# A change to a kernel

A Trainium2 kernel in raw Bass. Each change is traced through the code before it is run; then its result is given, and at the end why.

## The inputs

From the reference program:

~~~python
D_MODEL = 1024
BATCH = 1
SEQ = 256
DEPTH = 2
D_MIX = D_MODEL
GROUP_W = D_MIX // 4
ROPE_THETA = 500000.0
NORM_EPS = 1e-6
Q_BLOCK = 128
NEG = -1e30
FORCE = 1e4
F32 = jnp.float32
MLA_HEADS = 4
MLA_NOPE = 64
MLA_ROPE = 32
MLA_V = GROUP_W // MLA_HEADS
MLA_Q_RANK = 192
MLA_KV_RANK = 128
NSA_HEADS = 4
NSA_HD = GROUP_W // NSA_HEADS
NSA_ROT = NSA_HD // 4
CMP_STRIDE = 16
CMP_LEN = 2 * CMP_STRIDE
SEL_LEN = 64
SEL_TOPN = 16
WINDOW = 512
LRU_W = GROUP_W
LRU_BLOCKS = 4
LRU_BW = LRU_W // LRU_BLOCKS
LRU_C = 8.0
CONV_W = 4
SSD_HEADS = 4
SSD_HD = GROUP_W // SSD_HEADS
SSD_GROUPS = 2
SSD_STATE = 128
SSD_CHUNK = 128
SSD_DI = SSD_HEADS * SSD_HD
SSD_XBC = SSD_DI + 2 * SSD_GROUPS * SSD_STATE
MLA_COLS = MLA_Q_RANK + MLA_KV_RANK + MLA_ROPE
NSA_COLS = NSA_HEADS * NSA_HD + 6 * NSA_HD + 3 * NSA_HEADS
LRU_COLS = 2 * LRU_W
SSD_COLS = SSD_DI + SSD_XBC + SSD_HEADS
IN_COLS = MLA_COLS + NSA_COLS + LRU_COLS + SSD_COLS
D_FF = 3584
N_EXPERTS = 8
TOP_K = 2
~~~

The reference program's inputs, by name, type and shape:

~~~text
x: float32 [1, 256, 1024]
positions: int32 [256]
norm_mix: float32 [2, 1024]
w_in: float32 [2, 1024, 2544]
mla_q_norm: float32 [2, 192]
mla_w_uq: float32 [2, 192, 384]
mla_kv_norm: float32 [2, 128]
mla_w_ukv: float32 [2, 128, 512]
nsa_cmp_pe: float32 [2, 2, 32, 64]
nsa_w_cmp: float32 [2, 2, 2048, 64]
lru_conv_w: float32 [2, 4, 256]
lru_conv_b: float32 [2, 256]
lru_w_gate: float32 [2, 2, 4, 64, 64]
lru_b_gate: float32 [2, 2, 256]
lru_lambda: float32 [2, 256]
ssd_conv_w: float32 [2, 4, 768]
ssd_conv_b: float32 [2, 768]
ssd_dt_bias: float32 [2, 4]
ssd_a_log: float32 [2, 4]
ssd_d: float32 [2, 4]
group_norm: float32 [2, 4, 256]
w_out: float32 [2, 1024, 1024]
norm_ffn: float32 [2, 1024]
ffn_w_gate: float32 [1, 1024, 3584]
ffn_w_up: float32 [1, 1024, 3584]
ffn_w_down: float32 [1, 3584, 1024]
moe_router: float32 [1, 1024, 8]
moe_w_gate: float32 [1, 8, 1024, 3584]
moe_w_up: float32 [1, 8, 1024, 3584]
moe_w_down: float32 [1, 8, 3584, 1024]
norm_final: float32 [1024]
~~~

## The kernel

This version passes the check below. Parts that the changes do not touch are left out, as marked.

~~~python
from contextlib import ExitStack
import numpy as np
import concourse.bass as bass
from concourse import mybir
F32 = mybir.dt.float32
F32R = mybir.dt.float32r
I32 = mybir.dt.int32
U32 = mybir.dt.uint32
ALU = mybir.AluOpType
ACT = mybir.ActivationFunctionType
AX = mybir.AxisListType
P = 128
# ... lines 13 to 15 left out
MLA_H, NOPE, ROPE, QR, KVR = 4, 64, 32, 192, 128
QK = NOPE + ROPE
HD, NROT, NH = 64, 16, 4
CSTRIDE, CLEN = 16, 32
SSD_H, SSD_G = 4, 2
GW = 256
RING = 7
SLOT = 2048
FC = 512
SPLIT = 3
RW = 64
W_OUT_ORDER = (0, 3, 2, 1)
def trunk(nc, x, positions, norm_mix, w_in, mla_q_norm, mla_w_uq, mla_kv_norm, mla_w_ukv, nsa_cmp_pe,
# ... lines 29 to 32 left out
    S = x.shape[1]
    L = norm_mix.shape[0]
    TB = S // P
# ... lines 36 to 39 left out
    NE = moe_w_gate.shape[1]
    NC = S // CSTRIDE - 1
    O_NSA = QR + KVR + ROPE
# ... lines 43 to 51 left out
    UT = O_LRU + SSD_H
# ... lines 53 to 59 left out
    with ctx:
        def sb(name, shape, dt=F32):
            return ctx.enter_context(nc.sbuf_tensor(name, shape, dt))
        def sem(name):
            return ctx.enter_context(nc.semaphore(name))
        ring = sb("ring", [P, RING, SLOT])
        ident = sb("ident", [P, P])
# ... lines 67 to 83 left out
        ssd_par = sb("ssd_par", [P, L, 3, SSD_H])
        neg_a = sb("neg_a", [P, L, SSD_H])
# ... lines 86 to 108 left out
        def take(*shape):
            n = int(np.prod(shape))
            at = used[0]
            used[0] += n
            assert used[0] <= WORK, used
            v = work[:, at:at + n]
            if len(shape) > 1:
                names = " ".join("abcd"[:len(shape)])
                v = v.rearrange(f"p ({names}) -> p {names}", **dict(zip("bcd", shape[1:])))
            return v
# ... lines 119 to 145 left out
        utok = take(TB, UT)
        assert used[0] <= split_at
        def at(start, *shape):
            used[0] = start
            return take(*shape)
        mix_bufs = []
        for l in range(L):
            i0 = (BASE_MIX[l] + 7) % SPLIT
            b1, b2 = (split_at + SLOT * i for i in (i0, SPLIT + i0))
            b3, b4, b5, b6 = (split_at + SLOT * (SPLIT * j + (i0 + i) % SPLIT) for j in range(2) for i in (1, 2))
            mix_bufs.append((
# ... lines 157 to 163 stand in the diff
        junk = take(2, 256)
        vtok_at = used[0]
        cqn = take(TB, QR)
        ckvn = take(TB, KVR)
        vtok = at(vtok_at, TB, MLA_H, HD + 1)
        used[0] = vtok_at + TB * (QR + KVR)
        rt = take(4, TB * 4 * 16)
        gates = take(TB, 3 * NH)
        dts = take(6, TB, SSD_H)
        ot = take(GW)
        assert used[0] <= in_scratch
# ... lines 175 to 180 stand in the diff
                return prob[:, n % 2, 0, 0:P].rearrange("p (h k) -> p h k", h=4)[:, :, 0:NC]
            return prob[:, n % 2, :, 0:(tb + 1) * P]
        assert used[0] <= dense_end
        used[0] = dense_end
        zs = take(TB, GW)
# ... lines 186 to 226 left out
        sel = take(TB, NE)
# ... lines 228 to 243 left out
        banks = [ctx.enter_context(nc.psum_tensor(f"bank{i}", [P, 512], F32)) for i in range(8)]
# ... lines 245 to 250 left out
        for_dve, dve_took = sem("for_dve"), sem("dve_took")
        for_act, act_took = sem("for_act"), sem("act_took")
        lam_args, lam_logs, half_b_ready = sem("lam_args"), sem("lam_logs"), sem("half_b_ready")
        rope_args, trig_ready = sem("rope_args"), sem("trig_ready")
        ms_ready, rstd_ready = sem("ms_ready"), sem("rstd_ready")
        hn_ready, proj_done = sem("hn_ready"), sem("proj_done")
        yT_hi_ready, yT_lo_ready = sem("yT_hi_ready"), sem("yT_lo_ready")
# ... lines 258 to 263 stand in the diff
        ym_ready = sem("ym_ready")
        o_ready, yn_ready, yT_ready = sem("o_ready"), sem("yn_ready"), sem("yT_ready")
        lru_conv, ssd_conv = sem("lru_conv"), sem("ssd_conv")
        lru_vec, lru_act, ssd_vec, ssd_act = sem("lru_vec"), sem("lru_act"), sem("ssd_vec"), sem("ssd_act")
        hi_ready, lo_ready, units_used = sem("hi_ready"), sem("lo_ready"), sem("units_used")
        hT_hi_ready, ident_ready = sem("hT_hi_ready"), sem("ident_ready")
# ... lines 270 to 306 left out
        AJ = [(br, tb) for br in ("mla", "sel", "win", "cmp") for tb in range(TB)]
        KV0 = O_NSA + NH * HD
# ... lines 309 to 314 left out
        AT = {key: 2 * i for i, key in enumerate(FFN_ORDER)}
# ... lines 316 to 327 left out
        mark = {}
        block = ctx.enter_context(nc.Block())
        @block.tensor
        def _(pe):
            gave = [0, 0]
            def bank(who):
                k = gave[who]
                gave[who] += 1
                if k >= 4:
                    pe.wait_ge((dve_took, act_took)[who], k - 3)
                elif who == 1 and k == 3:
                    pe.wait_ge(par_taken, 1)
                return banks[4 * who + k % 4]
            given = [0, 0]
            def give(mm, who):
                given[who] += 1
                s = (for_dve, for_act)[who]
                filled_by[who].append((s, given[who]))
                mm.then_inc(s, 1)
# ... lines 347 to 391 left out
            def ffn(n, base, x_hi, x_lo, u0, s0, more=None, first=False):
                def project(bank0, c, h, at):
                    if first and bank0 == 0 and c == 0:
                        pe.wait_ge(x0_lo, h + 1)
                    for low in (False, True):
                        w = parts_of(u0, base, at, low).rearrange("p (k n) -> p k n", k=4)
                        for i in range(n):
                            for k in range(4):
                                t = slice(i * P, (i + 1) * P)
                                if n == TB and bank0 == 0 and c == 0 and i == 0 and k % 2 == 0 and not low:
                                    pe.wait_ge(dve_took, mark["raw", 1] + 2 * h + k // 2 + 1)
# ... lines 403 to 458 left out
            for l in range(L):
# ... lines 460 to 462 left out
                (qtok, kcat, xb, xbc, qT, kT, nqT, kswT, kcT, ckv, nacs, cvals, cin, xtok, xdt, dec1, kvT2,
                 dec0) = mix_bufs[l]
                def by_token(p, n, first):
                    b = [bank(1), bank(1)]
                    for h in range(2):
                        for low in (False, True):
                            w = parts_of(p, p, h, low).rearrange("p (k n) -> p k n", k=4)
                            for tb in range(TB):
                                t = slice(tb * P, (tb + 1) * P)
                                for k in range(4):
                                    if first and tb == 0 and k % 2 == 0 and not low:
                                        pe.wait_ge(dve_took, mark["raw", 2 * l] + 2 * h + k // 2 + 1)
                                    mm = products3(b[tb][:, 0:n], hT_hi[:, 4 * h + k, t], hT_lo[:, 4 * h + k, t],
                                                   w[:, k, 0:n], h == 0 and k == 0, h == 1 and k == 3, low)
                                if h == 1 and low and tb == 0:
                                    give(mm, 1)
                        mm.then_inc(units_used, 1)
                    filled_by[1].append((units_used, p + 2))
                def by_channel(p, who, z=False, between=None):
                    b = [bank(who) for _ in range(4)]
                    for h in range(2):
                        if h == 1 and between is not None:
                            between()
                        for low in (False, True):
                            w = parts_of(p, p, h, low).rearrange("p (k n) -> p k n", k=4)
                            for i in range(4):
                                for k in range(4):
                                    start, stop = h == 0 and k == 0, h == 1 and k == 3
                                    if z and i >= 2:
                                        t = slice((i - 2) * P, (i - 1) * P)
# ... lines 493 to 500 left out
                                if h == 1 and low and i < 3:
                                    give(mm, who)
                        mm.then_inc(units_used, 1)
                    filled_by[who].append((units_used, p + 2))
                def turn_latents():
                    pe.wait_ge(cn_ready, l + 1)
                    b = bank(0)
                    for i in range(2):
                        for tb in range(TB):
                            mm = pe.transpose(b[0:96, (2 * i + tb) * P:(2 * i + tb + 1) * P],
                                              cqn[:, tb, i * 96:(i + 1) * 96], ident[:, :])
                    give(mm, 0)
                    b = bank(0)
                    for tb in range(TB):
                        mm = pe.transpose(b[:, tb * P:(tb + 1) * P], ckvn[:, tb, :], ident[:, :])
                    give(mm, 0)
                    mark["latT", l] = gave[0]
                def up_project():
                    pe.wait_ge(dve_took, mark["latT", l])
                    pe.wait_ge(mixw_in, 96 * (l + 1))
                    for tb in range(TB):
                        b = bank(1)
# ... lines 523 to 525 left out
                        give(mm, 1)
                        b = bank(1)
                        give(pe.matmul(b[:, :], ckvT[:, tb * P:(tb + 1) * P], w_ukv[:, :], start=True, stop=True), 1)
                    mark["qkv", l] = gave[1]
                by_token(p, UA, True)
                by_token(p + 2, UB + SSD_H, False)
                mark["u", l] = gave[1]
                pe.wait_ge(rdiag_ready, l + 1)
                b = bank(1)
                for tb in range(TB):
                    mm = pe.matmul(b[:, tb * P:(tb + 1) * P], ones[:, :], rdiag[:, tb, :], start=True, stop=True)
                give(mm, 1)
                mark["rrow", l] = gave[1]
                by_channel(p + 4, 0)
                by_channel(p + 6, 1, between=turn_latents)
                mark["D", l] = gave[1]
# ... lines 542 to 555 stand in the diff
                        v = utok[:, tb, KV0 + c * HD:KV0 + (c + 1) * HD]
                        t = slice(c * S + tb * P, c * S + (tb + 1) * P)
                        pe.transpose(b[0:HD, t], v, ident[:, :])
                        mm = pe.matmul(b[HD:P, t], v, ident[:, :], start=True, stop=True)
                give(mm, 1)
                b = bank(1)
                for i in range(2):
                    for tb in range(TB):
                        mm = pe.transpose(b[0:HD, i * S + tb * P:i * S + (tb + 1) * P],
                                          utok[:, tb, KV0 + (2 + 2 * i) * HD:KV0 + (3 + 2 * i) * HD], ident[:, :])
                give(mm, 1)
                mark["nsa", l] = gave[1]
                pe.wait_ge(qk_roped, l + 1)
                for src in (qtok, kcat):
                    for hp in range(2):
                        b = bank(1)
                        for i in range(2):
                            for tb in range(TB):
                                mm = pe.transpose(b[0:QK, (2 * i + tb) * P:(2 * i + tb + 1) * P],
                                                  src[:, tb, 2 * hp + i, :], ident[:, :])
                        give(mm, 1)
                pe.wait_ge(act_took, gave[1])
                def keep_busy(b, times):
                    for _ in range(times):
                        pe.matmul(b[:, 0:2 * P], ident[:, :], cbias[:, :], start=True, stop=True)
                def scores(n):
                    br, tb = AJ[n]
                    t0, t1 = tb * P, (tb + 1) * P
# ... lines 584 to 602 stand in the diff
                    pe.wait_ge(exp_ready, 8 * l + n + 1)
                    nb = 1 if br == "cmp" else tb + 1
                    if br == "cmp":
                        pe.wait_ge(masked, 2 * l + tb + 1)
                    for g in range(nb):
                        b = bank(1)
                        if br == "cmp":
                            give(pe.transpose(b[:, 0:P], prob[:, n % 2, 0, 0:P], ident[:, :]), 1)
                            continue
                        for i in range(4):
                            h, kb = divmod(4 * g + i, nb)
                            mm = pe.transpose(b[:, i * P:(i + 1) * P],
                                              prob[:, n % 2, h, kb * P:(kb + 1) * P], ident[:, :])
                        give(mm, 1)
                    mark["probT", l, n] = gave[1]
                def products(n):
                    br, tb = AJ[n]
                    if br == "cmp":
                        pe.wait_ge(dve_took, mark["cmp", l])
                    if n == 0:
                        b_cmp = bank(0)
                        pe.wait_ge(sum_cols, 3 * l + 1)
                    if br in ("sel", "win"):
                        pe.wait_ge(sum_cols, 3 * l + 3)
                    b = bank(0)
                    if n == 0:
                        compress(b_cmp)
                    if n == 6:
                        keep_busy(b, 3)
                    pe.wait_ge(act_took, mark["probT", l, n])
                    nb = tb + 1
                    if br == "cmp":
                        mm = pe.matmul(b[:, 0:GW], probT[:, n % 2, 0:P], cvals.rearrange("p h d -> p (h d)"),
                                       start=True, stop=True)
                        nb = 0
                    for h in range(4):
                        for kb in range(nb):
                            i = h * nb + kb
                            v = {"mla": vtok[:, kb, h, :],
                                 "sel": utok[:, kb, KV0 + 3 * HD:KV0 + 4 * HD + 1],
                                 "win": utok[:, kb, KV0 + 5 * HD:KV0 + 6 * HD + 1]}[br]
                            mm = pe.matmul(b[:, h * (HD + 1):(h + 1) * (HD + 1)], probT[:, n % 2, i * P:(i + 1) * P], v,
                                           start=(kb == 0), stop=(kb == nb - 1))
                    give(mm, 0)
                    mark["pv", l, n] = gave[0]
                def compress(b):
                    pe.wait_ge(cin_ready, l + 1)
                    for c in range(2):
                        for j in range(CLEN // 2):
                            mm = pe.matmul(b[0:NC, c * HD:(c + 1) * HD], cin[:, j, c, :], w_cmp[:, j, c * HD:(c + 1) * HD],
                                           start=(j == 0), stop=(j == CLEN // 2 - 1))
                    give(mm, 0)
                    mark["ckv", l] = given[0]
                def turn_keys():
                    pe.wait_ge(dve_took, mark["ckv", l])
                    b = bank(0)
                    pe.transpose(b[0:HD, 0:NC], ckv[0:NC, 0:HD], ident[0:NC, 0:NC])
                    pe.wait_ge(spread_ready, 1)
                    give(pe.matmul(b[:, HD:2 * HD], spread[0:NC, :, :].rearrange("p h k -> p (h k)"),
                                   ckv[0:NC, HD:2 * HD], start=True, stop=True), 0)
                    mark["cmp", l] = gave[0]
                def lru_gates():
                    pe.wait_ge(lru_conv, l + 1)
                    pe.wait_ge(misc_in, 16 * N_MISC)
                    for g in range(2):
                        b = bank(1)
                        for i in range(2):
                            mm = pe.matmul(b[:, i * S:(i + 1) * S], lru_w[:, l, g, i, :], xb[:, i, :], start=True,
                                           stop=True)
                        give(mm, 1)
                    mark["lgate", l] = gave[1]
                def ssd_sums():
                    b = bank(0)
                    pe.wait_ge(ssd_act, 3 * l + 2)
                    for tb in range(TB):
                        for i in range(2):
                            mm = pe.transpose(b[:, tb * GW + i * P:tb * GW + (i + 1) * P],
                                              xbc[:, i, tb * P:(tb + 1) * P], ident[:, :])
                    give(mm, 0)
# ... lines 682 to 705 left out
                def ssd_products():
                    pe.wait_ge(dve_took, mark["cb", l])
# ... lines 708 to 735 left out
                def project_output(i):
                    if i == 0:
                        pe.wait_ge(act_took, gave[1])
# ... lines 739 to 782 left out
                pe.wait_ge(act_took, gave[1])
                if l > 0:
                    pe.wait_ge(dve_took, gave[0])
# ... lines 786 to 897 left out
        def _(sp):
# ... lines 899 to 976 left out
            for half in range(2):
                cols = slice(half * 512, (half + 1) * 512)
# ... lines 979 to 982 left out
        def _(pool):
# ... lines 984 to 998 left out
            link(pool.memset(ident[:, :], 0.0))
            pool.affine_select(out=ident[:, :], in_=ident[:, :], compare_op=ALU.not_equal, fill=1.0, base=0,
# ... lines 1001 to 1021 left out
            for tb in range(TB):
                for m, fill in ((cmask, 0.0), (cmbias, NEG)):
                    link(pool.affine_select(out=m[:, tb, :], in_=m[:, tb, :], compare_op=ALU.is_ge, fill=fill,
                                            base=tb * P - (CLEN - 1), pattern=[[-CSTRIDE, NC]],
# ... lines 1026 to 1030 left out
            def roots(n, i=0, last=True):
                c0 = 4 * sets[0] + i
                sets[0] += last
                sets[1] += n
                pool.wait_ge(ms_ready, sets[1])
                link(pool.tensor_scalar(stat[:, c0:c0 + n], stat[:, c0:c0 + n], EPS, None, ALU.add))
# ... lines 1037 to 1042 stand in the diff
                    for i, src in enumerate((ssd_dt_bias, ssd_a_log, ssd_d)):
                        pool.dma_start(ssd_par[:, :, i, :], src[:, :].partition_broadcast(P)).then_inc(misc_in, 16)
                    pool.wait_ge(lru_w_zero, 1)
                    for odd in range(2):
                        o = odd * 64
                        pool.dma_start(lru_w[o:o + 64, :, :, :, o:o + 64].rearrange("i l g k j -> i (l g k) j"),
# ... lines 1049 to 1054 left out
                        .then_inc(late_in, 16)
                    pool.dma_start(gfin[:, :], norm_final[:].partition_broadcast(P)).then_inc(late_in, 16)
                roots(4)
                pool.wait_ge(*filled_by[0][mark["latT", l] - 1])
                pool.memset(vtok[:, :, :, HD:HD + 1], 1.0).then_inc(sum_cols, 1)
                pool.wait_ge(gate_th, l + 1)
# ... lines 1061 to 1066 stand in the diff
                if l == 0:
                    pool.wait_ge(*filled_by[0][mark["cmp", 0] - 1])
                    mixer_weights(1)
                roots(1, 0, False)
                roots(1, 1)
            for tb in range(TB):
# ... lines 1073 to 1099 left out
        def _(act):
# ... lines 1101 to 1106 left out
            def filled():
                b = banks[4 + took[0] % 4]
                act.wait_ge(*filled_by[1][took[0]])
                took[0] += 1
                return b
# ... lines 1112 to 1122 left out
            def split(p, dmas=1, n=512):
# ... lines 1124 to 1128 left out
                act.activation(dst[:, :, 0:n], slot_k(p)[:, :, 0:n], ACT.Copy).then_inc(hi_ready, 1)
            def split_turned(norm, groups=range(4)):
                l, which = divmod(norm, 2)
                c0 = PR["ffn" if which else "mix"]
                for g in groups:
                    n = mark["raw", norm] + g
                    act.wait_ge(*filled_by[0][n])
                    for k in range(2):
                        hi = act.activation(hT_hi[:, 2 * g + k, :], banks[n % 4][:, k * S:(k + 1) * S], ACT.Copy,
                                            scale=par[:, l, c0 + 2 * g + k:c0 + 2 * g + k + 1])
                    hi.then_inc(hT_hi_ready, 1)
            def ffn(n, base, u0, s0, fill0, filled0, ahead, more=None):
                landed = [0] * RING
                def split(at):
# ... lines 1143 to 1148 left out
                    act.activation(w_hi[:, (base + at) % SPLIT, :], ring[:, i, :], ACT.Copy).then_inc(hi_ready, 1)
                def turned(c):
                    for i in range(n):
                        v = (c * n + i) % 2
                        act.wait_ge(hidT_done, s0 + (c * n + i + 1))
                        act.activation(hidT_hi[:, v, :], banks[2 + v][:, :], ACT.Copy).then_inc(hidT_hi_ready, 1)
# ... lines 1155 to 1179 left out
            for l in range(L):
                p = BASE_MIX[l]
                (qtok, kcat, xb, xbc, qT, kT, nqT, kswT, kcT, ckv, nacs, cvals, cin, xtok, xdt, dec1, kvT2,
                 dec0) = mix_bufs[l]
                if l == 0:
                    act.wait_ge(dve_took, 1)
# ... lines 1186 to 1198 left out
                split(p + 2, 2, UB + SSD_H)
# ... lines 1200 to 1207 left out
                for unit, n in ((0, UA), (1, UB + SSD_H)):
                    split(p + 3 + 2 * unit, 1 if unit else 2, 512 if unit else UB + SSD_H)
                    split(p + 4 + 2 * unit)
                    for tb in range(TB):
                        b = filled()
                        act.activation(utok[:, tb, unit * UA:unit * UA + n], b[:, 0:n], ACT.Copy,
                                       scale=rstd[:, 20 * l + tb:20 * l + tb + 1])\
                            .then_inc(act_took, 1)
                b = filled()
                act.activation(rrow[:, :], b[:, 0:S], ACT.Copy).then_inc(act_took, 1)
                act.wait_ge(act_took, took[0])
                for tb in range(TB):
                    mean_square(5 * l + 1, tb, utok[:, tb, 0:QR], QR, junk[:, 0, 0:QR])
                    mean_square(5 * l + 1, 2 + tb, utok[:, tb, QR:QR + KVR], KVR, junk[:, 1, 0:KVR])
                act.activation(gates[:, :, :], utok[:, :, O_LRU - 3 * NH:O_LRU], ACT.Tanh, scale=0.5)\
# ... lines 1223 to 1232 left out
                for i in range(4):
                    b = filled()
                    act.activation(xraw[:, i, 3:3 + S], b[:, 0:S], ACT.Copy).then_inc(act_took, 1)
                for tb in range(TB):
                    b = filled()
                    act.activation(qtok[:, tb, :, :], b[:, 0:MLA_H * QK].rearrange("p (h d) -> p h d", h=MLA_H),
                                   ACT.Copy).then_inc(act_took, 1)
# ... lines 1240 to 1249 stand in the diff
                b = filled()
                act.activation(kswT[0:HD, :, :], b[0:HD, :].rearrange("p (c t) -> p c t", c=2), ACT.Copy)\
                    .then_inc(act_took, 1)
                for dst in (qT, kT):
                    for hp in range(2):
                        b = filled()
                        act.activation(dst[0:QK, 2 * hp:2 * hp + 2, :],
                                       b[0:QK, :].rearrange("p (h t) -> p h t", h=2), ACT.Copy)\
                            .then_inc(act_took, 1)
                def exps(n):
                    br, tb = AJ[n]
                    act.wait_ge(dve_took, mark["scores", l, n])
                    for h in range(4):
                        p_ = prob_of(n)[:, h, :]
                        if br == "cmp":
# ... lines 1265 to 1269 left out
                def turned_probs(n):
                    br, tb = AJ[n]
                    if n >= 2:
                        act.wait_ge(*filled_by[0][mark["pv", l, n - 2] - 1])
                    for i in range(1 if br == "cmp" else tb + 1):
                        b = filled()
                        w = P if br == "cmp" else 512
                        act.activation(probT[:, n % 2, i * 512:i * 512 + w], b[:, 0:w], ACT.Copy)\
                            .then_inc(act_took, 1)
                for n in range(len(AJ) + 1):
# ... lines 1280 to 1283 left out
                    if n < len(AJ):
# ... lines 1285 to 1287 left out
                    if n == 0:
                        if l == 0:
                            act.wait_ge(half_b_ready, 1)
                        for g in range(2):
                            b = filled()
# ... lines 1293 to 1295 left out
                            e.then_inc(act_took, 1)
# ... lines 1297 to 1303 left out
                    if n == 2:
                        act.wait_ge(ssd_conv, l + 1)
                        act.activation(xbc[:, :, :], xbc[:, :, :], ACT.Silu)
                        act.activation(zs[:, :, :], zs[:, :, :], ACT.Silu).then_inc(ssd_act, 1)
                    if n == 4:
                        act.wait_ge(dve_took, mark["pv", l, 1])
                        for tb in range(TB):
                            mean_square(5 * l + 2, tb, oa[:, tb, :], GW, junk[:, 0, :])
                        act.wait_ge(dve_took, mark["dec", l])
                        act.activation(dec0[:, :, :], dec0[:, :, :], ACT.Exp)
                        act.activation(dec1[:, :, :], dec1[:, :, :], ACT.Exp).then_inc(ssd_act, 1)
                    if n == 6:
                        act.wait_ge(rstd_ready, 8 * l + 4)
                        for tb in range(TB):
                            r0 = 4 * (5 * l + 2) + tb
                            e = act.activation(yn[:, 0, tb, :], oa[:, tb, :], ACT.Copy, scale=rstd[:, r0:r0 + 1])
# ... lines 1320 to 1323 left out
                    if n == 7:
                        act.wait_ge(dve_took, mark["yT", l, 0])
                        act.activation(yT_hi[:, 0:2, :], yT[:, 0:2, :], ACT.Copy).then_inc(yT_hi_ready, 1)
                    if n == 8:
                        act.wait_ge(dve_took, mark["yT", l, 2])
                        act.activation(yT_hi[:, 2:4, :], yT[:, 2:4, :], ACT.Copy).then_inc(yT_hi_ready, 1)
# ... lines 1330 to 1332 left out
                        act.wait_ge(dve_took, mark["lsq", l])
# ... lines 1334 to 1338 left out
                act.activation(yT_hi[:, 4:6, :], yT[:, 4:6, :], ACT.Copy).then_inc(yT_hi_ready, 1)
                split(p + 12)
                split(p + 13)
                act.wait_ge(dve_took, mark["yT", l, 1])
                act.activation(yT_hi[:, 6:8, :], yT[:, 6:8, :], ACT.Copy).then_inc(yT_hi_ready, 1)
# ... lines 1344 to 1379 left out
            def split_tokens(jobs_before, u_read=None):
# ... lines 1381 to 1383 left out
                act.activation(xT_hi[:, :, :], xg[:, :, :], ACT.Copy).then_inc(xT_hi_ready, 1)
            for h in range(2):
                act.wait_ge(xg0_took, h + 1)
                act.activation(xT_hi[:, 4 * h:4 * h + 4, :], xg[:, 4 * h:4 * h + 4, :], ACT.Copy).then_inc(x0_hi, 1)
            act.wait_ge(x0_hi, 2)
            act.activation(flag2[:, :], ones[:, 0:1], ACT.Copy).then_inc(xT_hi_ready, 1)
# ... lines 1390 to 1422 left out
        def _(dve):
# ... lines 1424 to 1443 left out
            def filled():
                b = banks[took[0] % 4]
                dve.wait_ge(*filled_by[0][took[0]])
                took[0] += 1
                return b
            def take_bank(ins):
                ins.then_inc(dve_took, 1)
                dve.wait_ge(dve_took, took[0])
            def empty_bank(ins):
                ins.then_inc(dve_took, 1)
# ... lines 1454 to 1488 left out
            def split_turned(norm, groups=range(4)):
                l, which = divmod(norm, 2)
                c0 = PR["ffn" if which else "mix"]
# ... lines 1492 to 1574 left out
            for l in range(L):
# ... lines 1576 to 1629 left out
                dve.wait_ge(act_took, mark["u", l])
# ... lines 1631 to 1638 left out
                for tb in range(TB):
                    dve.tensor_scalar(cqn[:, tb, :], utok[:, tb, 0:QR], rstd[:, r0 + tb:r0 + tb + 1], None, ALU.mult)
                    ins = dve.tensor_scalar(ckvn[:, tb, :], utok[:, tb, QR:QR + KVR],
# ... lines 1642 to 1644 left out
                dve.wait_ge(act_took, mark["rrow", l])
                for i in range(4):
                    b = filled()
                    empty_bank(dve.tensor_tensor(lraw[:, i, 3:3 + S], b[:, 0:S], rrow[:, :], ALU.mult))
                cosn, sinn = trig[:, 1, :, 0:16:2], trig[:, 0, :, 0:16:2]
                def rope_nsa(c0, n, step):
                    v = utok[:, :, c0:c0 + n * step].rearrange("p t (h d) -> p t h d", h=n)
# ... lines 1652 to 1654 left out
                step(rope_nsa(O_NSA, NH, HD))
                b = filled()
# ... lines 1657 to 1659 left out
                b = filled()
# ... lines 1661 to 1664 left out
                v = utok[:, :, QR + KVR:QR + KVR + ROPE]
# ... lines 1666 to 1681 left out
                dve.wait_ge(act_took, mark["D", l])
                dve.wait_ge(dve_took, took[0])
                tell(conv(xb, lraw, "lcw", "lcb", 2, 0, 2), "lru_conv", lru_conv)
                link(dve.tensor_tensor(xraw[:, 0:4, 3:3 + S], xraw[:, 0:4, 3:3 + S],
                                       rrow.unsqueeze(1).broadcast_to([P, 4, S]), ALU.mult))
                step(conv(xbc, xraw, "scw", "scb", 6, 0, 3))
                dve.wait_ge(act_took, mark["qkv", l])
                sh = [P, TB, MLA_H, ROPE // 2]
                v = qtok[:, :, :, NOPE:QK]
                step(rope((v[:, :, :, 0:16], v[:, :, :, 16:32]), trig[:, 1, :, :].unsqueeze(2).broadcast_to(sh),
                          trig[:, 0, :, :].unsqueeze(2).broadcast_to(sh), sh))
                kpe = utok[:, :, QR + KVR:QR + KVR + ROPE].unsqueeze(2).broadcast_to([P, TB, MLA_H, ROPE])
                tell(dve.tensor_copy(kcat[:, :, :, NOPE:QK], kpe), "qk_roped", qk_roped)
                for i in range(2):
                    b = filled()
                    empty_bank(dve.tensor_tensor(xraw[:, 4 + i, 3:3 + S], b[:, 0:S], rrow[:, :], ALU.mult))
                for tb in range(TB):
                    b = filled()
                    empty_bank(dve.tensor_scalar(zs[:, tb, :], b[:, 0:GW], rstd[:, 20 * l + tb:20 * l + tb + 1], None,
                                                 ALU.mult))
                step(conv(xbc, xraw, "scw", "scb", 6, 3, 4))
                dve.wait_ge(act_took, mark["nsa", l])
                for half in range(2):
                    r = slice(half * HD, (half + 1) * HD)
                    at = half * (CLEN // 2)
                    src = kvT2[r, :, at:at + 16 * NC].rearrange("p c (n j) -> p j c n", j=16)
                    pos = pe_t[r, l, :, :].rearrange("p c j -> p j c").unsqueeze(3)\
                        .broadcast_to([HD, CLEN // 2, 2, NC])
                    ins = dve.tensor_tensor(cin[r, :, :, :], src, pos, ALU.add)
                tell(ins, "cin", cin_ready)
                dve.wait_ge(gate_th, l + 1)
                step(dve.tensor_scalar(gates[:, :, :], gates[:, :, :], 0.5, 0.5, ALU.mult, ALU.add))
                def score_rows(n):
                    br, tb = AJ[n]
# ... lines 1716 to 1728 stand in the diff
                def mask_cmp(n):
                    tb = AJ[n][1]
                    dve.wait_ge(exp_ready, 8 * l + n + 1)
                    tell(dve.tensor_tensor(prob_of(n), prob_of(n),
                                           cmask[:, tb:tb + 1, :].broadcast_to([P, 4, NC]), ALU.mult),
                         "masked", masked)
                weighed = {}
                def weights_of(n, sums):
                    br, tb = AJ[n]
                    weighed[n] = step(dve.reciprocal(coef[:, n, :], sums))
                    if br != "mla":
                        i = ("cmp", "sel", "win").index(br)
                        after(weighed[n])
                        weighed[n] = step(dve.tensor_tensor(coef[:, n, :], coef[:, n, :],
                                                            gates[:, tb, i:i + 3 * NH - 2:3], ALU.mult))
                def outputs(n):
                    br, tb = AJ[n]
                    b = filled()
                    w = HD if br == "cmp" else HD + 1
                    heads = b[:, 0:4 * w].rearrange("p (h d) -> p h d", h=4)
                    if br != "cmp":
                        weights_of(n, heads[:, :, HD])
                    after(weighed[n])
                    c = coef[:, n, :].unsqueeze(2).broadcast_to([P, 4, HD])
                    dst = {"mla": oa[:, tb, :], "sel": ob[:, tb, :]}.get(br, ot[:, :])
                    out_ins = dve.tensor_tensor(dst.rearrange("p (h d) -> p h d", h=4),
                                                heads[:, :, 0:HD], c, ALU.mult)
                    if br in ("win", "cmp"):
# ... lines 1757 to 1759 left out
                    if br in ("win", "cmp"):
                        ins = dve.tensor_tensor(ob[:, tb, :], ob[:, tb, :], ot[:, :], ALU.add)
                        if n == len(AJ) - 1:
# ... lines 1763 to 1765 left out
                def turned_output(grp):
                    b = filled()
# ... lines 1768 to 1778 left out
                for n in range(len(AJ) + 2):
                    if n >= 2 and AJ[n - 2][0] == "cmp":
                        dve.wait_ge(exp_ready, 8 * l + n - 1)
                        weights_of(n - 2, rsum[:, n - 2, :])
                    if n < len(AJ):
                        score_rows(n)
                    if n == 4:
                        b = filled()
                        empty_bank(dve.tensor_copy(xtok[:, :, :], b[:, :].rearrange("p (t c) -> p t c", t=TB)))
                        b = filled()
                        take_bank(dve.tensor_scalar(nacs[:, :, :], b[:, 0:TB * SSD_H].rearrange("p (t h) -> p t h", t=TB),
                                                    -1.0, None, ALU.mult))
                        for hp in range(2):
                            b = filled()
                            for i in range(2):
                                h = 2 * hp + i
                                dve.scalar_tensor_tensor(out=dec0[:, h, :], in0=b[:, i * S:(i + 1) * S],
                                                         scalar=nacs[:, 0, h:h + 1], in1=dbound[:, :],
                                                         op0=ALU.add, op1=ALU.min)
                                ins = dve.scalar_tensor_tensor(out=dec1[:, h, :], in0=b[:, i * S + P:(i + 1) * S],
                                                               scalar=nacs[:, 1, h:h + 1], in1=dbound[:, 0:P],
                                                               op0=ALU.add, op1=ALU.min)
                            empty_bank(ins)
                        for tb in range(TB):
                            step(dve.tensor_tensor(xdt[:, tb, :].rearrange("p (h d) -> p h d", h=SSD_H),
                                                   xtok[:, tb, :].rearrange("p (h d) -> p h d", h=SSD_H),
                                                   dts[:, 4, tb, :].unsqueeze(2).broadcast_to([P, SSD_H, HD]), ALU.mult))
                    if n == 2:
                        b = filled()
# ... lines 1808 to 1826 left out
                    if n == 1:
                        dve.wait_ge(act_took, mark["lgate", l])
# ... lines 1829 to 1854 left out
                    if n == 6:
# ... lines 1856 to 1874 left out
                        dve.wait_ge(dve_took, took[0])
# ... lines 1876 to 1952 left out
            c0 = 4 * (5 * (L - 1) + 4)
# ... lines 1954 to 1966 left out
            signal(dve.tensor_tensor(sel[:, :, :], hot[:, 0, :, :], hot[:, 1, :, :], ALU.add), "sel", sel_ready)
# ... lines 1968 to 2155 left out
~~~

## The check

Each version is built for the chip and then run in the instruction-level simulator with its race detector on. The run must end, and the outputs must be finite and agree with the reference within bounds. A version can fail by a data race, a semaphore race, a deadlock, NaN or inf, wrong values, a read of memory that it has not written, or a refusal by the build. The simulator fills memory that was never written with NaN and refuses most reads of bytes that still belong to an earlier tile.

## Change 1, to the kernel above

~~~diff
--- before.py
+++ after.py
@@ -157,7 +157,7 @@
                 at(b1, TB, MLA_H, QK), take(TB, MLA_H, QK),
                 at(b2, 2, S), take(6, S),
                 at(b3, MLA_H, S), take(MLA_H, S),
-                at(b4, NH, S), take(2, S), take(NC), take(2 * HD), take(TB, SSD_H), take(4, HD),
+                at(b4, NH // 2, S), take(2, S), take(NC), take(2 * HD), take(TB, SSD_H), take(4, HD),
                 at(b5, CLEN // 2, 2, NC), take(TB, GW), take(TB, GW), take(SSD_H, P), at(used[0] - SSD_H * P, 2, S),
                 at(b6, SSD_H, S)))
         used[0] = split_end
@@ -175,6 +175,11 @@
         used[0] = in_scratch
         prob = take(2, 4, S)
         probT = take(2, 8 * P)
+        def heads_of(n):
+            br, tb = AJ[n]
+            if br == "mla":
+                return [[0, 1, 2, 3]] if tb == 0 else [[0, 1], [2, 3]]
+            return [[0, 2], [1, 3]]
         def prob_of(n):
             br, tb = AJ[n]
             if br == "cmp":
@@ -258,6 +263,7 @@
         spread_ready = sem("spread_ready")
         sum_cols = sem("sum_cols")
         half_made, last_sums = sem("half_made"), sem("last_sums")
+        keys_in = sem("keys_in")
         cn_ready = sem("cn_ready")
         qk_roped, nsa_roped, cin_ready, gate_th = sem("qk_roped"), sem("nsa_roped"), sem("cin_ready"), sem("gate_th")
         exp_ready, masked = sem("exp_ready"), sem("masked")
@@ -542,14 +548,13 @@
                 by_channel(p + 8, 0, z=True, between=up_project)
                 p += 10
                 pe.wait_ge(nsa_roped, l + 1)
+                b = bank(1)
                 for hp in range(2):
-                    b = bank(1)
-                    for i in range(2):
-                        c0 = O_NSA + (2 * hp + i) * HD
-                        for tb in range(TB):
-                            mm = pe.transpose(b[0:HD, (2 * i + tb) * P:(2 * i + tb + 1) * P],
-                                              utok[:, tb, c0:c0 + HD], ident[:, :])
-                    give(mm, 1)
+                    c0 = O_NSA + 2 * hp * HD
+                    for tb in range(TB):
+                        mm = pe.transpose(b[:, (2 * hp + tb) * P:(2 * hp + tb + 1) * P],
+                                          utok[:, tb, c0:c0 + 2 * HD], ident[:, :])
+                give(mm, 1)
                 b = bank(1)
                 for c in range(2):
                     for tb in range(TB):
@@ -584,19 +589,23 @@
                     nk = NC if br == "cmp" else t1
                     if br == "cmp":
                         pe.wait_ge(dve_took, mark["cmp", l])
-                    per = 4 if br == "cmp" else 512 // nk
-                    for g in range(4 // per):
-                        b = bank(0)
-                        if n == 7:
-                            keep_busy(b, 2)
-                        for i in range(per):
-                            h = g * per + i
-                            q, k = {"mla": (qT[0:QK, h, t0:t1], kT[0:QK, h, 0:nk]),
-                                    "cmp": (nqT[0:HD, h, t0:t1], kcT[0:HD, :]),
-                                    "sel": (nqT[0:HD, h, t0:t1], kswT[0:HD, 0, 0:nk]),
-                                    "win": (nqT[0:HD, h, t0:t1], kswT[0:HD, 1, 0:nk])}[br]
+                        pe.wait_ge(keys_in, 32 * (l + 1))
+                    elif br == "sel":
+                        pe.wait_ge(keys_in, 32 * l + 16)
+                    groups = heads_of(n)
+                    held = [bank(0) for _ in groups]
+                    if n == 7:
+                        keep_busy(held[0], 2)
+                    for i in range(len(groups[0])):
+                        for b, heads in zip(held, groups):
+                            h = heads[i]
+                            r = slice(h % 2 * HD, (h % 2 + 1) * HD)
+                            nq = nqT[r, h // 2, t0:t1]
+                            q, k = {"mla": (qT[0:QK, h, t0:t1], kT[0:QK, h, 0:nk]), "cmp": (nq, kcT[r, :]),
+                                    "sel": (nq, kswT[r, 0, 0:nk]), "win": (nq, kswT[r, 1, 0:nk])}[br]
                             mm = pe.matmul(b[:, i * nk:(i + 1) * nk], q, k, start=True, stop=True)
-                        give(mm, 0)
+                            if i == len(heads) - 1:
+                                give(mm, 0)
                     mark["scores", l, n] = gave[0]
                 def turn_probs(n):
                     br, tb = AJ[n]
@@ -1037,6 +1046,8 @@
                 pool.tensor_tensor(rstd[:, c0:c0 + n], stat[:, c0:c0 + n], minus_half[:, 0:n], ALU.pow)\
                     .then_inc(rstd_ready, 1)
             for l in range(L):
+                (qtok, kcat, xb, xbc, qT, kT, nqT, kswT, kcT, ckv, nacs, cvals, cin, xtok, xdt, dec1, kvT2,
+                 dec0) = mix_bufs[l]
                 roots(1, 0, False)
                 roots(1, 1)
                 if l == 0:
@@ -1061,6 +1072,10 @@
                 pool.memset(utok[:, :, KV0 + 6 * HD:KV0 + 6 * HD + 1], 1.0).then_inc(sum_cols, 1)
                 pool.wait_ge(*filled_by[1][mark["nsa", l] - 1])
                 pool.memset(utok[:, :, KV0 + 4 * HD:KV0 + 4 * HD + 1], 1.0).then_inc(sum_cols, 1)
+                pool.wait_ge(act_took, mark["nsa", l])
+                pool.dma_start(kswT[HD:P, :, :], kswT[0:HD, :, :]).then_inc(keys_in, 16)
+                pool.wait_ge(dve_took, mark["cmp", l])
+                pool.dma_start(kcT[HD:P, :], kcT[0:HD, :]).then_inc(keys_in, 16)
                 roots(2, 0, False)
                 roots(2, 2)
                 roots(2)
@@ -1240,10 +1255,9 @@
                     v = filled()[:, :].rearrange("p (h d) -> p h d", h=MLA_H)
                     act.activation(kcat[:, tb, :, 0:NOPE], v[:, :, 0:NOPE], ACT.Copy)
                     act.activation(vtok[:, tb, :, 0:HD], v[:, :, NOPE:], ACT.Copy).then_inc(act_took, 1)
-                for hp in range(2):
-                    b = filled()
-                    act.activation(nqT[0:HD, 2 * hp:2 * hp + 2, :],
-                                   b[0:HD, :].rearrange("p (h t) -> p h t", h=2), ACT.Copy).then_inc(act_took, 1)
+                b = filled()
+                act.activation(nqT[:, :, :], b[:, :].rearrange("p (h t) -> p h t", h=2), ACT.Copy)\
+                    .then_inc(act_took, 1)
                 b = filled()
                 act.activation(kvT2[:, :, :], b[:, :].rearrange("p (c t) -> p c t", c=2), ACT.Copy)\
                     .then_inc(act_took, 1)
@@ -1716,13 +1730,11 @@
                     nk = NC if br == "cmp" else (tb + 1) * P
                     if n >= 2:
                         dve.wait_ge(act_took, mark["probT", l, n - 2])
-                    per = 4 if br == "cmp" else 512 // nk
                     scale = float(QK if br == "mla" else HD) ** -0.5
                     m = cmbias[:, tb, :] if br == "cmp" else cbias[:, P - tb * P:2 * P]
-                    for g in range(4 // per):
+                    for heads in heads_of(n):
                         b = filled()
-                        for i in range(per):
-                            h = g * per + i
+                        for i, h in enumerate(heads):
                             ins = dve.tensor_tensor_reduce(prob_of(n)[:, h, :], b[:, i * nk:(i + 1) * nk], m,
                                                            -scale, -NEG, ALU.add, ALU.min, rmin[:, n, h:h + 1])
                         empty_bank(ins)
~~~

### Trace

1. The hunks in order.
- `nqT` shrinks from `(NH, S)` to `(2, S)` at `b4`; `kswT`, `kcT`, `ckv`, `nacs`, `cvals` move down 512 words.
- New `heads_of(n)`: mla keeps its grouping; sel, win and cmp use `[[0, 2], [1, 3]]`.
- New semaphore `keys_in`.
- PE: four 128-column transposes of NSA queries into one ACT bank, one `give` in place of two.
- PE `scores`: banks taken up front in `held`, matmuls interleaved, odd heads on partitions 64:128, waits on `keys_in`.
- Pool: unpacks `mix_bufs[l]`.
- Pool: two SBUF to SBUF DMAs copy `kswT` and `kcT` from partitions 0:64 to 64:128, each adding 16 to `keys_in`.
- ACT: one copy into `nqT` in place of two.
- DVE `score_rows`: loops over `heads_of(n)`.

2. Layout. With S=256, NC=15, the `b4` group in words: nqT 0..512, kswT 512..1024, kcT 1024..1039, ckv to 1167, nacs to 1175, cvals to 1431. Before it ended at 1943. It stays inside the 2048-word slot and lies within the word range used before.

3. Query layout. TB=2. Transpose (hp, tb) writes columns `(2*hp+tb)*128`: 0, 128, 256, 384. Its input `utok[:, tb, c0:c0+128]` holds heads 2hp and 2hp+1, so partitions 0:64 carry head 2hp and 64:128 head 2hp+1. ACT views the bank as `(h t)` with h=2, so `nqT[:, hp, tb*128+j]` is token tb*128+j. PE reads `nqT[r, h // 2, t0:t1]` with `r` at `h % 2 * 64`: h=0 gives (0:64, 0), h=1 (64:128, 0), h=2 (0:64, 1), h=3 (64:128, 1). All match. One `give(mm, 1)` meets one `filled()` on ACT; `mark["nsa", l]` is still the `kswT` bank. `pe.wait_ge(act_took, gave[1])` before `scores` covers the `nqT` write.

4. Row tiles and banks. The Trainium skill (PSUM — Partial Sum Buffer) states that writes from different row tiles must not share a bank at once. Group `[0, 2]` uses partitions 0:64 only and writes `held[0]`; `[1, 3]` uses 64:128 and writes `held[1]`. Both operands start at the same partition. For n=7, `keep_busy(held[0], 2)` is a full-array matmul, not a second disjoint row tile, and the following `start=True` matmuls overwrite their columns. Widths: sel tb=1 has nk=256, columns 0:256 and 256:512, one bank.

5. Bank counting on the DVE side. AJ: 0,1 mla; 2,3 sel; 4,5 win; 6,7 cmp. Banks per n: 1, 2, 2, 2, 2, 2, 2, 2; n=2, 4, 6, 7 gain one. For n=2, `held` takes k and k+1; i=0 writes both, i=1 gives group 0 then group 1, so `filled_by[0]` order equals bank order. DVE's `for heads in heads_of(n)` calls `filled()` and `empty_bank` the same number of times, and maps column block i to head `heads[i]` as PE does. For mla tb=1: i=0 heads 0, 2; i=1 heads 1, 3; `held[0]` holds 0, 1 as DVE expects. `bank` for k+1 needs `dve_took >= k-2`, banks given earlier or consumed in index order; taking it one step early asks only for banks below k. In `products(0)`, `b_cmp` and `b` are both given before the function returns, so nothing is left held. The PE loop over n is left out; PE and DVE shift together.

6. First DMA, `kswT`. Source written by ACT's copy with `.then_inc(act_took, 1)`; pool waits `act_took >= mark["nsa", l]`, which is that copy's count. Is the destination 64:128 still in use by the slot's earlier contents (`b4` lies in the split slots)? PE gives the `kswT` bank after `by_channel(p + 8, ...)`, and the Trainium skill (TensorE: Matmul & The Clock Gate) states matmuls complete in program order, so those reads are done; ACT's writes to the slot come before those reads. Before the change the `xb`, `xbc` and `cvals` groups already reused full partitions of these slots. Later reuse: the DMA completes before `scores(2)`, and ACT's `split(p + 12)` follows `dve_took >= mark["yT", l, 1]`-style waits and `exps` that depend on those scores. Closed.

7. Second DMA, `kcT`. Pool waits `dve_took >= mark["cmp", l]`, the same count PE uses before reading `kcT`; the DVE write at n==3 is left out. 64 rows of 60 bytes, fp32 to fp32, from Pool: legal. `ckv` begins at word 1039, untouched.

8. Does `keys_in` count unambiguously? Layer 0: sel waits 16, cmp waits 32; layer 1: 48 and 64. The Trainium skill (DMA: Bandwidth & Descriptors) warns that two DMAs in flight on one semaphore let the count of 16 be filled by the second. So the question is whether DMA 2 can start before PE's wait for 16 passes. DMA 2 issues after `dve_took >= mark["cmp", l]`. That bank is given in `turn_keys`, after `dve_took >= mark["ckv", l]`, given in `compress` inside `products(0)`. DVE's loop runs `score_rows(n)` first, then the `n == 2` block with `filled()`; `outputs(n-2)` runs in trip n. Bank order: `products(0)` takes `b_cmp` before `b`, and `outputs(0)` is in trip 2, after `score_rows(2)` in that trip. The `n == 1` block starts with the `lgate` wait; its remaining lines are left out. The printed order places the `ckv` take in trip 2 after `score_rows(2)`, so `scores(2)` banks come before the ckv bank and the cmp bank in index order. `dve_took >= mark["cmp"]` then implies `scores(2)` was given, hence PE passed `keys_in >= 16` with only DMA 1 issued. n=3 waits 16 again, already met. Layer 1's DMA 1 follows `act_took >= mark["nsa", 1]`, after PE passed 32. Ordered.

9. Win reads. `scores(4)` reads `kswT[64:128, 1]` with no own wait; PE passed `keys_in >= 16` at n=2 earlier in its stream. Covered.

10. Deadlock through Pool. The new waits stand before `roots(2, 0, False)`, `roots(2, 2)`, `roots(2)`. Does `mark["cmp", l]` depend on those roots? `rstd_ready` counts per layer: 1, 2, then `roots(4)` is 3, then 4, matching `act.wait_ge(rstd_ready, 8 * l + 4)` at n==6; total 2+1+3+2=8. That root needs `mean_square` at ACT n==4, after `mark["pv", l, 1]`. The cmp bank is needed by `scores(6)` in the passing order and is taken by DVE around trips 2 to 3, before ACT's n==6. The `sum_cols` memsets stand before the new waits, so `products(2)` is not blocked. DMA 1 depends only on `act_took`. No cycle found.

11. Weighing. Layout, bank counts and row-tile placement agree. The riskiest access is the shared `keys_in` wait for 16, closed by `pool.wait_ge(dve_took, mark["cmp", l])` with the cmp bank coming after `scores(2)`; part of that order lies in left-out lines, so a semaphore race remains the residual risk, then a race on the DMA destination. The forecast is a pass.

Verdict before the run: it passes the check (chance of passing: 70 in 100).

### Result

The version passed the check.

## Why change 1 passed

A near version failed with a data race:

~~~text
PsumBankConflict: PSUM bank conflict (core 0): PE WRITE(bank2) and the earlier PE WRITE(bank2) both use PSUM bank 2, partitions 0-31, and nothing orders them: the earlier instruction is PE instruction #470 and engine PE is only synchronized with PE instructions through #457. PSUM collision: two Tensor Engine matmuls from different row tiles (stationary operands at SBUF partitions 0 and 64, tiling mode 64x128) write the same PSUM bank quadrant (partitions 0-127 and 0-127) without ordering. The PE array runs different row tiles of one tiling mode concurrently; on trn2 this is NRT error 1004 (PSUM_COLLISION) at 4 or more fp32 columns per matmul and silently wrong sums at 1-2 columns.
[cut]
~~~

From that version to this one:

~~~diff
--- before.py
+++ after.py
@@ -176,4 +176,9 @@
         prob = take(2, 4, S)
         probT = take(2, 8 * P)
+        def heads_of(n):
+            br, tb = AJ[n]
+            if br == "mla":
+                return [[0, 1, 2, 3]] if tb == 0 else [[0, 1], [2, 3]]
+            return [[0, 2], [1, 3]]
         def prob_of(n):
             br, tb = AJ[n]
@@ -588,11 +593,11 @@
                     elif br == "sel":
                         pe.wait_ge(keys_in, 32 * l + 16)
-                    per = 4 if br == "cmp" else 512 // nk
-                    for g in range(4 // per):
-                        b = bank(0)
-                        if n == 7:
-                            keep_busy(b, 2)
-                        for i in range(per):
-                            h = g * per + i
+                    groups = heads_of(n)
+                    held = [bank(0) for _ in groups]
+                    if n == 7:
+                        keep_busy(held[0], 2)
+                    for i in range(len(groups[0])):
+                        for b, heads in zip(held, groups):
+                            h = heads[i]
                             r = slice(h % 2 * HD, (h % 2 + 1) * HD)
                             nq = nqT[r, h // 2, t0:t1]
@@ -600,5 +605,6 @@
                                     "sel": (nq, kswT[r, 0, 0:nk]), "win": (nq, kswT[r, 1, 0:nk])}[br]
                             mm = pe.matmul(b[:, i * nk:(i + 1) * nk], q, k, start=True, stop=True)
-                        give(mm, 0)
+                            if i == len(heads) - 1:
+                                give(mm, 0)
                     mark["scores", l, n] = gave[0]
                 def turn_probs(n):
@@ -1725,11 +1731,9 @@
                     if n >= 2:
                         dve.wait_ge(act_took, mark["probT", l, n - 2])
-                    per = 4 if br == "cmp" else 512 // nk
                     scale = float(QK if br == "mla" else HD) ** -0.5
                     m = cmbias[:, tb, :] if br == "cmp" else cbias[:, P - tb * P:2 * P]
-                    for g in range(4 // per):
+                    for heads in heads_of(n):
                         b = filled()
-                        for i in range(per):
-                            h = g * per + i
+                        for i, h in enumerate(heads):
                             ins = dve.tensor_tensor_reduce(prob_of(n)[:, h, :], b[:, i * nk:(i + 1) * nk], m,
                                                            -scale, -NEG, ALU.add, ALU.min, rmin[:, n, h:h + 1])
~~~

The riskiest place is `scores`. The change puts odd NSA heads on partitions 64:128 through `r = slice(h % 2 * HD, (h % 2 + 1) * HD)`, so even and odd heads become different row tiles. Step 4 gives the rule: different row tiles must not write one bank at the same time.

The near version kept `h = g * per + i`. For sel with tb=0, nk=128 and `per = 4`, so heads 0 to 3 wrote one `bank(0)` back to back. Its message names stationary operands at partitions 0 and 64, tiling mode 64x128, both writing bank2 unordered. The pair is likely two neighbouring heads of that first sel step; the message does not name them. In the original kernel the same loop was safe because every NSA head read `0:HD` and every mla head `0:QK`, one row tile per bank.

This version returns `[[0, 2], [1, 3]]` from `heads_of` for sel, win and cmp and takes `held = [bank(0) for _ in groups]`. Heads 0 and 2 (0:64) write `held[0]`, heads 1 and 3 (64:128) write `held[1]`. DVE walks the same `heads_of(n)`, so column block i maps to `heads[i]` on both sides. Behaviour on the chip: not run.

The trace in hindsight. Step 4 decided it: one row tile per held bank, the rule the near version broke. One detail of step 6 is false: the wait on `mark["yT", l, 1]` stands after `split(p + 12)`, not before it; the printed waits of that kind before it are on `mark["yT", l, 0]` and `mark["yT", l, 2]`. Steps 5, 7, 8 and 10 rested on left-out lines: PE's loop over n and DVE's `n == 1`, `n == 2` and `n == 3` blocks. Step 6's later-reuse argument leaned on an order that the printed lines do not fully show. Step 11 ranked the shared `keys_in` wait above the bank grouping as the risk. The pass settles, for the simulator, the doubts over that wait, the DMA destinations and a cycle through Pool.

To carry over. When a change moves matmul operands to partitions 64:128 beside others at 0:64, list which PSUM bank each row tile writes and check that no bank takes unordered writes from both. Then check that the reader's column-to-head mapping follows the new grouping.
